# Conv-FFN up projection: order of the operand forms and of the seven products in the first block's second token half

A Trainium2 kernel in Tile, reviewed for correctness before it was run.

## The reference

~~~python
import jax
import jax.numpy as jnp
from jax import lax
import numpy as np
D_MODEL = 1024
BATCH = 1
SEQ = 1024
DEPTH = 2
N_META = 16
NORM_EPS = 1e-6
SSM_D_INNER = 2 * D_MODEL
SSM_HEAD_DIM = 64
SSM_HEADS = SSM_D_INNER // SSM_HEAD_DIM
SSM_GROUPS = 4
SSM_HEADS_PER_GROUP = SSM_HEADS // SSM_GROUPS
SSM_STATE = 128
SSM_CONV = 4
SSM_CHUNK = 256
SSM_CONV_DIM = SSM_D_INNER + 2 * SSM_GROUPS * SSM_STATE
SSM_IN_DIM = SSM_D_INNER + SSM_CONV_DIM + SSM_HEADS
SB_HEAD_DIM = 64
SB_HEADS = D_MODEL // SB_HEAD_DIM
SB_WIDTH = SB_HEADS * SB_HEAD_DIM
SB_Q_BLOCK = 128
D_FF = 256 * ((8 * D_MODEL // 3 + 255) // 256)
FFN_CONV = 3
kernel_name = 'hybrid_ssd_stickbreaking_yoco'
def _rmsnorm(x, g):
    x32 = x.astype(jnp.float32)
    y = x32 * lax.rsqrt(jnp.mean(x32 * x32, axis=-1, keepdims=True) + NORM_EPS)
    return (y * g.astype(jnp.float32)).astype(x.dtype)
def _causal_dwconv(x, w, bias):
    width = w.shape[0]
    L = x.shape[1]
    xp = jnp.pad(x, ((0, 0), (width - 1, 0), (0, 0)))
    y = xp[:, 0:L] * w[0] + bias
    for k in range(1, width):
        y = y + xp[:, k:k + L] * w[k]
    return y
def _ssd_mixer(u, w_in, conv_w, conv_b, dt_bias, a_log, d_skip, gate_g, w_out):
    b, L, _ = u.shape
    G, E, P, N, Q = SSM_GROUPS, SSM_HEADS_PER_GROUP, SSM_HEAD_DIM, SSM_STATE, SSM_CHUNK
    f32 = jnp.float32
    z, xbc, dt_raw = jnp.split(u @ w_in, [SSM_D_INNER, SSM_D_INNER + SSM_CONV_DIM], axis=-1)
    xbc = jax.nn.silu(_causal_dwconv(xbc, conv_w, conv_b))
    xs, b_in, c_in = jnp.split(xbc, [SSM_D_INNER, SSM_D_INNER + G * N], axis=-1)
    dt = jax.nn.softplus(dt_raw.astype(f32) + dt_bias.astype(f32))
    a = -jnp.exp(a_log.astype(f32))
    pf = (-N_META) % Q
    pe = (-(pf + L)) % Q
    nc = (pf + L + pe) // Q
    def to_chunks(t, tail):
        return jnp.pad(t, ((0, 0), (pf, pe), (0, 0))).reshape((b, nc, Q) + tail)
    x_c = to_chunks(xs, (G, E, P)).astype(f32)
    b_c = to_chunks(b_in, (G, N)).astype(f32)
    c_c = to_chunks(c_in, (G, N)).astype(f32)
    dt_c = to_chunks(dt, (G, E))
    xdt = x_c * dt_c[..., None]
    a_cs = jnp.cumsum(jnp.transpose(dt_c * a.reshape(G, E), (0, 3, 4, 1, 2)), axis=-1)
    causal = jnp.tril(jnp.ones((Q, Q), dtype=bool))
    decay_in = jnp.exp(jnp.where(causal, a_cs[..., :, None] - a_cs[..., None, :], -jnp.inf))
    cb = jnp.einsum('bclgn,bcsgn->bgcls', c_c, b_c)
    y_diag = jnp.einsum('bgcls,bgecls,bcsgep->bclgep', cb, decay_in, xdt)
    decay_to_end = jnp.exp(a_cs[..., -1:] - a_cs)
    chunk_states = jnp.einsum('bclgn,bgecl,bclgep->cbgepn', b_c, decay_to_end, xdt)
    chunk_decay = jnp.moveaxis(jnp.exp(a_cs[..., -1]), -1, 0)
    def step(state, inp):
        s_new, d = inp
        return state * d[..., None, None] + s_new, state
    _, prev_states = lax.scan(step, jnp.zeros((b, G, E, P, N), f32), (chunk_states, chunk_decay))
    y_off = jnp.einsum('bclgn,cbgepn,bgecl->bclgep', c_c, prev_states, jnp.exp(a_cs))
    y = (y_diag + y_off).reshape(b, nc * Q, SSM_D_INNER)[:, pf:pf + L]
    y = y + (xs.reshape(b, L, SSM_HEADS, P).astype(f32) * d_skip.astype(f32)[:, None]).reshape(b, L, SSM_D_INNER)
    hg = (y * jax.nn.silu(z.astype(f32))).reshape(b, L, G, SSM_D_INNER // G)
    hg = hg * lax.rsqrt(jnp.mean(hg * hg, axis=-1, keepdims=True) + NORM_EPS)
    hg = hg.reshape(b, L, SSM_D_INNER) * gate_g.astype(f32)
    return hg.astype(u.dtype) @ w_out
def _stick_breaking_attention(q, k, v):
    b, L, H, Dh = q.shape
    lp = -(-L // SB_Q_BLOCK) * SB_Q_BLOCK
    pad = ((0, 0), (0, lp - L), (0, 0), (0, 0))
    q, k, v = jnp.pad(q, pad), jnp.pad(k, pad), jnp.pad(v, pad)
    scale = Dh ** -0.5
    outs = []
    for i in range(lp // SB_Q_BLOCK):
        t0, t1 = i * SB_Q_BLOCK, (i + 1) * SB_Q_BLOCK
        logits = jnp.einsum('bthd,bshd->bhts', q[:, t0:t1], k[:, :t1]).astype(jnp.float32) * scale
        t_idx = t0 + jnp.arange(SB_Q_BLOCK)[:, None]
        s_idx = jnp.arange(t1)[None, :]
        visible = s_idx < t_idx
        log_keep = jnp.where(visible, jax.nn.log_sigmoid(-logits), 0.0)
        later = lax.cumsum(log_keep, axis=3, reverse=True) - log_keep
        log_w = jnp.where(visible, jax.nn.log_sigmoid(logits) + later, -jnp.inf)
        w = jnp.exp(log_w).astype(v.dtype)
        outs.append(jnp.einsum('bhts,bshd->bthd', w, v[:, :t1]))
    return jnp.concatenate(outs, axis=1)[:, :L]
def _conv_ffn(u, w_up, conv_w, conv_b, w_down):
    h = _causal_dwconv(u @ w_up, conv_w, conv_b)
    g, val = jnp.split(h, 2, axis=-1)
    return (jax.nn.silu(g) * val) @ w_down
def setup_inputs(seed: int = 0) -> dict:
    key = jax.random.key(seed)
    ks = jax.random.split(key, 32)
    n_a = DEPTH // 2
    n_b = DEPTH - n_a
    f32 = jnp.float32
    def nrm(k, shape, scale):
        return jax.random.normal(k, shape, f32) * scale
    def gain(k, shape):
        return 1.0 + 0.02 * jax.random.normal(k, shape, f32)
    dt0 = jnp.exp(jax.random.uniform(ks[6], (n_a, SSM_HEADS), f32, np.log(1e-3), np.log(1e-1)))
    dt_bias = dt0 + jnp.log(-jnp.expm1(-dt0))
    return {
        'x': jax.random.normal(ks[0], (BATCH, SEQ, D_MODEL), f32),
        'meta_tokens': nrm(ks[1], (N_META, D_MODEL), 1.0),
        'ssd_norm': gain(ks[2], (n_a, D_MODEL)),
        'ssd_w_in': nrm(ks[3], (n_a, D_MODEL, SSM_IN_DIM), D_MODEL ** -0.5),
        'ssd_conv_w': nrm(ks[4], (n_a, SSM_CONV, SSM_CONV_DIM), SSM_CONV ** -0.5),
        'ssd_conv_b': nrm(ks[5], (n_a, SSM_CONV_DIM), 0.02),
        'ssd_dt_bias': dt_bias,
        'ssd_a_log': jnp.log(jax.random.uniform(ks[7], (n_a, SSM_HEADS), f32, 1.0, 16.0)),
        'ssd_d_skip': jax.random.uniform(ks[8], (n_a, SSM_HEADS), f32, 0.5, 1.5),
        'ssd_gate_norm': gain(ks[9], (n_a, SSM_D_INNER)),
        'ssd_w_out': nrm(ks[10], (n_a, SSM_D_INNER, D_MODEL), SSM_D_INNER ** -0.5),
        'kv_norm': gain(ks[11], (D_MODEL,)),
        'w_kv': nrm(ks[12], (D_MODEL, 2 * SB_WIDTH), D_MODEL ** -0.5),
        'sb_norm': gain(ks[13], (n_b, D_MODEL)),
        'sb_w_q': nrm(ks[14], (n_b, D_MODEL, SB_WIDTH), D_MODEL ** -0.5),
        'sb_w_o': nrm(ks[15], (n_b, SB_WIDTH, D_MODEL), SB_WIDTH ** -0.5),
        'ffn_norm': gain(ks[16], (DEPTH, D_MODEL)),
        'ffn_w_up': nrm(ks[17], (DEPTH, D_MODEL, 2 * D_FF), D_MODEL ** -0.5),
        'ffn_conv_w': nrm(ks[18], (DEPTH, FFN_CONV, 2 * D_FF), FFN_CONV ** -0.5),
        'ffn_conv_b': nrm(ks[19], (DEPTH, 2 * D_FF), 0.02),
        'ffn_w_down': nrm(ks[20], (DEPTH, D_FF, D_MODEL), D_FF ** -0.5),
        'final_norm': gain(ks[21], (D_MODEL,)),
    }
def reference(x, meta_tokens, ssd_norm, ssd_w_in, ssd_conv_w, ssd_conv_b, ssd_dt_bias, ssd_a_log,
              ssd_d_skip, ssd_gate_norm, ssd_w_out, kv_norm, w_kv, sb_norm, sb_w_q, sb_w_o,
              ffn_norm, ffn_w_up, ffn_conv_w, ffn_conv_b, ffn_w_down, final_norm):
    b = x.shape[0]
    n_a = DEPTH // 2
    h = jnp.concatenate([jnp.broadcast_to(meta_tokens[None], (b, N_META, D_MODEL)).astype(x.dtype), x], axis=1)
    L = h.shape[1]
    k_shared = None
    v_shared = None
    for layer in range(DEPTH):
        if layer < n_a:
            h = h + _ssd_mixer(_rmsnorm(h, ssd_norm[layer]), ssd_w_in[layer], ssd_conv_w[layer],
                               ssd_conv_b[layer], ssd_dt_bias[layer], ssd_a_log[layer],
                               ssd_d_skip[layer], ssd_gate_norm[layer], ssd_w_out[layer])
        else:
            if layer == n_a:
                kv = _rmsnorm(h, kv_norm) @ w_kv
                k_shared, v_shared = jnp.split(kv.reshape(b, L, 2, SB_HEADS, SB_HEAD_DIM), 2, axis=2)
                k_shared, v_shared = k_shared[:, :, 0], v_shared[:, :, 0]
            j = layer - n_a
            q = (_rmsnorm(h, sb_norm[j]) @ sb_w_q[j]).reshape(b, L, SB_HEADS, SB_HEAD_DIM)
            o = _stick_breaking_attention(q, k_shared, v_shared).reshape(b, L, SB_WIDTH)
            h = h + o @ sb_w_o[j]
        h = h + _conv_ffn(_rmsnorm(h, ffn_norm[layer]), ffn_w_up[layer], ffn_conv_w[layer],
                          ffn_conv_b[layer], ffn_w_down[layer])
    return _rmsnorm(h, final_norm)[:, N_META:]
_drawn_inputs = setup_inputs
def setup_inputs(seed=0):
    import zlib
    import numpy as np
    out = dict(_drawn_inputs(seed))
    spreads = {}
    factors = {'ssd_gate_norm': 3.409,
     'kv_norm': 6.223,
     'sb_norm': 8.0,
     'ffn_norm': 3.678,
     'ffn_conv_b': 3.706,
     'final_norm': 2.754}
    for name, (base, spread) in spreads.items():
        noise = np.random.default_rng([zlib.crc32(name.encode()), seed]).standard_normal(out[name].shape)
        drawn = base * np.exp(spread * noise) if base else spread * noise
        out[name] = jnp.asarray(drawn.astype(out[name].dtype))
    for name, factor in factors.items():
        out[name] = (out[name] * factor).astype(out[name].dtype)
    return out
~~~

## The kernel before

This version passed the check below.

Parts that the change does not touch are left out, as marked.

~~~python
from contextlib import ExitStack
from itertools import cycle, islice
import concourse.bass as bass
import concourse.tile as tile
from concourse import mybir
from concourse._compat import with_exitstack
F32 = mybir.dt.float32
F32R = mybir.dt.float32r
AF = mybir.ActivationFunctionType
ALU = mybir.AluOpType
P = 128
D = 1024
KD = D // P
META = 16
SEQ = 1024
L = META + SEQ
EPS = 1e-6
CB = 116
CH = [(c * CB, min(CB, L - c * CB)) for c in range(9)]
TT = [(0, 348), (348, 348), (696, 344)]
TW = 352
QW = 1056
HALO = 4
NQ = 28
NFT = 6
HB = 2
FW = 264
# ... lines 28 to 39 left out
FFN = Tokens(0, 0), Tokens(META, HB)
GROUPS = 4
GH = 8
HEADS = GROUPS * GH
DI = 2048
ST = 128
FF = 2816
KF = FF // P
PAIRS = 8
SMB, LGB = 3, 2
NPOOL = 3
DT0 = 0
LAG = 2
BEHIND = 5
VISITS = (0, 1, 2), (3, 4, 5), (6, 7), (8,)
NW = 8
SUMS = ((6, 1), (3, 6), (7, 6), (3, 5), (5, 7)), ((4, 7), (2, 1))
LPOOL = ((2, 2), (2, 4), (2, 6), (2, 7))
XB, SQD = 9, (1, 4, 7)
SCALE = 0.125
SHARES = (3,) + 8 * (2,), 2 * (4, 3, 3) + (3, 3, 3), 3 * (4, 3, 3), (3,) + 7 * (2,) + (3,)
PIECE = 256
LOADS = {(1, 0): (0, 1), (2, 0): (2, 3), (2, 1): (4, 5), (2, 2): (6, 7)}
ADDS = {(1, 2): (0,), (1, 3): (1,), (2, 1): (2,), (2, 2): (3, 4), (2, 3): (5, 6), (2, 4): (7,)}
_PAR = {}
# ... lines 65 to 72 left out
NPAR = _n
# ... lines 74 to 84 left out
class Trunk:
    def __init__(self, ctx, tc, a):
        self.tc, self.nc, self.a = tc, tc.nc, a
        nc = self.nc
        self.cp = ctx.enter_context(tc.tile_pool(name="cp", bufs=1))
        self.qp = ctx.enter_context(tc.tile_pool(name="qp", bufs=NQ))
        self.tmps = ctx.enter_context(tc.tile_pool(name="up", bufs=8))
        self.wp = ctx.enter_context(tc.tile_pool(name="wp", bufs=3))
        self.mp = ctx.enter_context(tc.tile_pool(name="mp", bufs=2, space=bass.MemoryType.PSUM))
        self.sp = ctx.enter_context(tc.tile_pool(name="sp", bufs=SMB, space=bass.MemoryType.PSUM))
        self.dp = ctx.enter_context(tc.tile_pool(name="dp", bufs=1, space=bass.MemoryType.DRAM))
# ... lines 96 to 103 left out
    def Q(self, s, dt=F32):
        return self.qp.tile([P, QW], dt, tag="Q", name=self.nm(s))
    def tmp(self, s):
        return self.tmps.tile([P, TW], F32, tag="U", name=self.nm(s))
    def mm(self, s="mm"):
        return self.mp.tile([P, 512], F32, tag="mm", name=self.nm(s))
    def sm(self, s="sm"):
        return self.sp.tile([P, 512], F32, tag="sm", name=self.nm(s))
    def lg(self, s="lg"):
        return self.lp.tile([P, 512], F32, tag="lg", name=self.nm(s), bufs=LGB)
    def lg2(self, s="lg"):
        return self.lp.tile([P, 2, 512], F32, tag="lg", name=self.nm(s), bufs=1)
    def two_banks(self):
        return self.tc.tile_pool(name="lp", bufs=1, space=bass.MemoryType.PSUM)
    def ex(self, s="ex"):
        return self.sp.tile([P, 512], F32, tag="ex", name=self.nm(s), bufs=1)
    def small(self, s):
        return self.cp.tile([P, 4], F32, tag=s, name=self.nm(s), bufs=4)
# ... lines 122 to 126 left out
    def consts(self):
        nc, cp = self.nc, self.cp
        self.params = cp.tile([P, NPAR], F32, tag="params", name="params")
        self.first = cp.tile([P, KD], F32, tag="first", name="first")
        nc.gpsimd.dma_start(self.first, self.a["params"][:, :KD])
        self.ident = cp.tile([P, P], F32, tag="ident", name="ident")
# ... lines 133 to 135 left out
        self.one = cp.tile([P, 1], F32, tag="one", name="one")
        nc.vector.memset(self.one, 1.0)
        self.ones = cp.tile([P, P], F32, tag="ones", name="ones")
        nc.vector.memset(self.ones, 1.0)
        self.eps = cp.tile([P, 1], F32, tag="eps", name="eps")
        nc.vector.memset(self.eps, EPS)
        self.half_eps = cp.tile([P, 1], F32, tag="half_eps", name="half_eps")
        nc.vector.memset(self.half_eps, -0.5 * EPS)
        self.zero = cp.tile([P, HALO], F32, tag="zero", name="zero")
        nc.vector.memset(self.zero, 0.0)
        self.past = cp.tile([P, CB], F32, tag="past", name="past")
# ... lines 147 to 149 left out
    def load_w(self, src, n, gain=None, out=None):
        nc = self.nc
        w32 = self.wp.tile([P, 1024], F32, tag="w32", name=self.nm("w32"))
# ... lines 153 to 157 left out
        wh, wl = out or [self.wp.tile([P, 1024], F32R, tag=t, name=self.nm(t)) for t in ("wh", "wl")]
# ... lines 159 to 161 left out
    def behind(self, ins, other, reason):
        if other is not None:
            nosync = mybir.DependencyInfo(mybir.DependencyClass.NoSync, mybir.DependencyReason.DATA)
            self.tc.add_manual_dep(ins.ins, other.ins.name, nosync, reason=reason)
    def mm3(self, out, wh, wl, uh, ul, first, last, joins=False, tie=None):
        mm = self.nc.tensor.matmul
        self.behind(mm(out, wh, uh, start=first, stop=False, skip_group_check=joins), tie, "behind the sums of squares")
# ... lines 169 to 184 left out
    def ln_exp(self):
        self.tc.keep_in_program_order(self.nc.scalar.preload_act_table_set("natural_log_exp_and_others"))
    def rstd(self, accs, n, width, y=None, table=True):
        nc = self.nc
        if table:
# ... lines 190 to 232 left out
    def norm(self, h, j, u):
        s0, n = TT[j]
        if u is None:
            u = [(self.Q("uh", F32R), self.Q("ul", F32R)) for _ in range(KD)] + [self.rp.tile([P, QW], F32, tag="r", name=self.nm("r"))]
# ... lines 237 to 246 left out
    def scaled_project(self, w, u, j, q=None, bank=None):
# ... lines 248 to 251 left out
        return q
    def parts(self, t, u, s0, n, g, eng=None):
        nc = self.nc
        h, l = (x[:, HALO + s0 : HALO + s0 + n] for x in u)
# ... lines 256 to 278 left out
    def load_x(self, pool, mx, first):
        nc, a = self.nc, self.a
        H = HEADS
        ss = self.cp.tile([P, 9], F32, tag="ss0", name="ss0")
        nc.vector.memset(ss, 1.0)
        self.ln_exp()
        r9 = mx.tile([P, 3, 3], F32, tag="r9", name="r9")
        self.meta_d = self.dp.tile([KD, P, META], F32, tag="meta_d", name="meta_d")
        xs = []
        def load(c):
            t0, n = CH[c]
            xt = pool.tile([P, D], F32, tag="x", name=self.nm("x"), bufs=XB)
# ... lines 291 to 298 left out
        w32 = self.wp.tile([P, 1024], F32, tag="w32", name="w32_0")
        nc.sync.dma_start(w32, first)
        w0 = [self.wp.tile([P, 1024], F32R, tag=t, name=self.nm(t)) for t in ("wh", "wl")]
        wdt = self.wp.tile([P, 1024], F32, tag="w32", name="wdt")[:, : KD * H]
# ... lines 303 to 310 left out
        G = 3 * H
# ... lines 312 to 316 left out
        def square(c, tie):
            n = CH[c][1]
            t = self.wp.tile([P, D], F32, tag="wl", name=self.nm("junk"))
# ... lines 320 to 325 left out
        heads = mx.tile([P, 2, H], F32, tag="heads", name="heads")
        nc.gpsimd.dma_start(heads.rearrange("p i h -> p (i h)"), a["heads"].to_broadcast([P, 2 * H]))
        def factors(j, i, n):
            self.token_rstd(ss[:, 3 * j + i : 3 * j + i + n], CB, n, y=r9[:, i : i + n, j])
        def scale(c, parts, tie=None):
            n = CH[c][1]
            r = r9[:n, c % 3 : c % 3 + 1, c // 3]
# ... lines 333 to 424 left out
    def spill(self, rows, name):
        d = self.dp.tile([len(rows), P, L], F32, tag=name, name=name)
# ... lines 427 to 432 left out
    def fetch(self, src, s, t=None, front=0):
# ... lines 434 to 437 left out
        return t
    def accumulate(self, h, f, s0, n, w, ks, front=0, bank=None, base=0, new=False):
        ps = (bank or (self.ex if f % 3 == 2 else self.mm))("acc")
        c, o = slice(s0 - base, s0 - base + n), slice(front + s0, front + s0 + n)
# ... lines 442 to 450 left out
    def dt_path(self, ps, heads, cp):
        nc, a = self.nc, self.a
        H, C = HEADS, 9 * HEADS
        aneg = heads[:, 1]
        G = 3 * H
# ... lines 456 to 462 left out
        self.cols = cp.tile([P, 3, 9, H], F32, tag="cols", name="cols")
        R = slice(0, CB), slice(0, C)
# ... lines 465 to 491 left out
        self.cd = cp.tile([P, 9, H], F32, tag="cd", name="cd")
# ... lines 493 to 496 left out
        self.acs_d = self.dp.tile([9, H, CB], F32, tag="acs_d", name="acs_d")
        self.ea_d = self.dp.tile([9, H, CB], F32, tag="ea_d", name="ea_d")
# ... lines 499 to 530 left out
    def gate_group(self, u, g, x, acc, later):
        nc = self.nc
        tt = nc.vector.tensor_tensor
        def block(q):
            def tile(w, j):
# ... lines 536 to 540 left out
                later(j, lambda: product(j, z))
            def product(j, z):
                s0, n = TT[j]
                xq = x[q][:, s0 : s0 + n]
# ... lines 545 to 583 left out
    def settle(self):
# ... lines 585 to 587 left out
        for f in todo:
            f()
    def stream(self, blocks, w0=None, late=False):
        calls = {}
        todo = []
# ... lines 593 to 612 left out
    def ssd_decays(self, g, ct, c, pool):
# ... lines 614 to 617 left out
        dk = pool.tile([P, 1024], F32, tag="D", name=self.nm("D"))
# ... lines 619 to 622 left out
        if c:
            ce = pool.tile([P, GH * CB], F32, tag="E", name=self.nm("E"), bufs=2)
# ... lines 625 to 635 left out
    def ssd_front(self, g, x, bt, ct, c, dk, pool):
# ... lines 637 to 643 left out
        if c < 8:
            nc.tensor.transpose(pcb[:n, P : 2 * P], bt[:, t0:e], self.ident)
        nc.tensor.matmul(pcb[:n, :n], bt[:, t0:e], ct[:, t0:e], start=True, stop=True)
        px = self.lg("px")
        for q in range(4):
# ... lines 649 to 651 left out
        if c < 8:
            bk = pool.tile([P, P], F32, tag="bk", name=self.nm("bk"), bufs=2)
            nc.scalar.activation(bk[:n], pcb[:n, P : 2 * P], AF.Copy)
        cbm = pool.tile([P, CB], F32, tag="cbm", name=self.nm("cbm"), bufs=2)
        tt(cbm[:n, :n], pcb[:n, :n], self.past[:n, :n], op=ALU.mult)
        xdt = pool.tile([P, GH, 64], F32, tag="xdt", name=self.nm("xdt"), bufs=2)
        tt(xdt[:n], px, self.cols[:n, 0, cc, h0 : h0 + GH].unsqueeze(2).to_broadcast([n, GH, 64]), op=ALU.mult)
        tt(dk, dk, cbm[:n, :n].unsqueeze(1).to_broadcast([n, GH, n]), op=ALU.mult)
        if c < 8:
            xde = pool.tile([P, GH, 64], F32, tag="xde", name=self.nm("xde"), bufs=2)
            pieces(nc.gpsimd, xde[:n], xdt[:n], self.cols[:n, 2, cc, h0 : h0 + GH].unsqueeze(2).to_broadcast([n, GH, 64]), ALU.mult)
        return xdt, xde, bk
    def ssd_back(self, g, x, c, dk, ce, xdt, xde, bk, states, pool):
# ... lines 665 to 670 left out
        if c < 8:
            ps = self.lg("S")
            nc.tensor.matmul(ps, bk[:n], xde[:n].rearrange("p h d -> p (h d)"), start=True, stop=True)
            psv = ps.rearrange("p (h d) -> p h d", h=GH)
            if c == 0:
                new = pool.tile([P, GH, 64], F32, tag="state", name=self.nm("state"), bufs=2)
# ... lines 677 to 680 left out
        for i in range(GH):
            q, r = i // 2, 64 * (i % 2)
            y = py[r : r + 64, q * CB : q * CB + n]
            nc.tensor.matmul(y, xdt[:n, i, :], dk[:, i, :], start=True, stop=c == 0)
            if c:
                nc.tensor.matmul(y, state[:, i, :], ce[:, i, :], start=False, stop=True)
        for q in range(4):
            nc.vector.scalar_tensor_tensor(x[q][:, t0:e], x[q][:, t0:e], self.par("d_skip", 4 * g + q),
                                           py[:, q * CB : q * CB + n], op0=ALU.mult, op1=ALU.add)
        scaled = None
        if c < 7:
            scaled = pool.tile([P, GH, 64], F32, tag="state", name=self.nm("state"), bufs=2)
# ... lines 693 to 695 left out
    def mixer(self, mx):
        with self.tc.tile_pool(name="start", bufs=3) as pool:
# ... lines 698 to 700 left out
            rows = [[] for _ in range(4)]
            group = self.stream(self.in_group(u, 0, rows[0]), w0, True)
            for _ in range(3):
                next(group)
                next(front)
            next(dt)
        with self.tc.tile_pool(name="ssd", bufs=3) as pool:
# ... lines 708 to 710 left out
            self.ms_d, self.gr_d = (self.dp.tile([3, L], F32, tag=t, name=t) for t in ("ms_d", "gr_d"))
# ... lines 712 to 730 left out
            E = mybir.EngineType
            with self.tc.manual_schedule(engines={E.PE, E.DVE, E.Activation, E.Pool}):
                ahead = self.ssd_decays(0, rows[0][5], 0, pool)
                dk, ce = next(ahead)
                for g in range(GROUPS):
# ... lines 736 to 738 left out
                    for c in range(9):
# ... lines 740 to 742 left out
                        for _ in ahead:
                            pass
                        begun = False
                        ops = self.ssd_front(g, x, bt, ct, c, dk, pool)
                        now = dk, ce
                        for _ in range(sum(share[: c + 1]) - given):
                            next(work)
                            if not begun:
                                begun = True
                                nxt = (g, ct, c + 1) if c < 8 else (g + 1, rows[g + 1][5], 0) if g < 3 else None
                                ahead = self.ssd_decays(*nxt, pool) if nxt else iter([(None, None)])
# ... lines 754 to 790 left out
    def out_proj(self, y3, yd, ops, pool):
# ... lines 792 to 795 left out
        for g in range(3):
            if g:
                r = self.rp.tile([P, QW], F32, tag="r", name=self.nm("r"))
# ... lines 799 to 804 left out
            for f in range(KD):
                w = self.load_w(a["w_out_f"][g, f], 4 * P)
                if g == 0:
                    h[f] = self.Q("h")
                    self.nc.gpsimd.tensor_copy(h[f][:, :HB], self.zero[:, :HB])
                for k in LOADS.get((g, f), ()):
                    rows[k] = self.load_rows(k)
                for s0, n in TT:
                    self.accumulate(h, f, s0, n, lambda i, f: (w[0][:, i * P : i * P + P], w[1][:, i * P : i * P + P]), ops, HB, next(banks), new=g == 0)
                for k in ADDS.get((g, f), ()):
                    self.add_rows(h[k], rows.pop(k))
        half = lambda x: [self.split_half(y3[q][:, L // 2 * x : L // 2 * (x + 1)], "y") for q in range(4)]
# ... lines 817 to 821 left out
    def enter_ffn(self, layer, h, last, pool):
        nc, g = self.nc, FFN[layer]
        FN, S = g.tile, g.half
        r = self.rp.tile([P, QW], F32, tag="r", name=self.nm("r"))
        if not g.lead:
            nc.gpsimd.tensor_copy(r[:, :HB], self.zero[:, :HB])
        d = self.dp.tile([KD, P, g.n], F32, tag=f"hm{layer}", name=f"hm{layer}")
# ... lines 829 to 854 left out
        def form_tiles():
# ... lines 856 to 860 left out
            def wide():
                wide = [(self.Q("bh", F32R), self.Q("bl", F32R)) for _ in range(KD // 4)]
                for x in wide[1]:
                    nc.gpsimd.memset(x.bitcast(F32)[:, HB + 2 * FN : 2 * FW], 0.0)
                both = [tuple(x[:, k % 2 * 2 * FW : k % 2 * 2 * FW + HB + 2 * FN] for x in wide[k // 2]) for k in range(KD // 2)]
                out[1] = [tuple(x[:, : HB + FN] for x in hl) for hl in both]
                out[5] = [tuple(x[:, FN :] for x in hl) for hl in both]
                return both
            return out, own, wide
        def store(j, m=1):
# ... lines 871 to 881 left out
        def first(sums):
            yield
            nc.tensor.matmul(ms[0][:, : g.span(0)[1]], self.ones, sums, start=True, stop=True)
            factors(0)
            yield
# ... lines 887 to 898 left out
    def square_row(self, ms, h, f, s0, n, m):
# ... lines 900 to 907 left out
        if m - 1 <= f and m < KD:
            self.last_ms = self.nc.tensor.matmul(ms[:, :n], self.ones, q, start=f == m - 1, stop=f == KD - 1, skip_group_check=True)
    def ft(self, pool, s="ft"):
        return pool.tile([P, 2 * FW], F32, tag="ft", name=self.nm(s), bufs=NFT)
    def forms(self, layer, h, r, t, tiles, pool):
        nc, gain, FN = self.nc, f"ffn_norm{layer}", FFN[layer].tile
        N, N2 = HB + FN, HB + 2 * FN
        K = range(KD // 2)
        out, own, wide = tiles
        s = slice(2 * FN * t, 2 * FN * t + N2)
        new = slice(s.start + HB * t, s.stop)
        b1, b2 = [h[k][:, s] for k in K], [h[k + KD // 2][:, s] for k in K]
        b11, b12, b21, b22 = [[b[:, c] for b in rows] for rows in (b1, b2) for c in (slice(0, N), slice(FN, N2))]
        def product(ks, part):
            c = slice(new.start, s.start + N) if part == 0 else slice(s.start + N, new.stop)
            for k in ks:
                nc.vector.scalar_tensor_tensor(h[k][:, c], h[k][:, c], self.par(gain, k), r[:, c], op0=ALU.mult, op1=ALU.mult)
        last = [None, None]
        def parts(hls, xs):
            for hl, x in zip(hls, xs):
                hi = nc.scalar.activation(hl[0], x, AF.Copy)
                low = nc.vector.tensor_tensor(hl[1], x, hl[0].bitcast(F32), op=ALU.subtract)
                if t:
                    self.behind(hi, last[0], "behind the factors and the form in front")
                    self.behind(low, last[1], "behind the form in front")
                    last[:] = hi, low
            self.last_high, self.last_low = hi, low
        def two(x):
            return x[:, : 2 * FW].rearrange("p (k c) -> p k c", c=FW)[:, :, :N]
        def form(i, xs, joint=False):
            hl = own(i)
            if joint:
                parts([tuple(two(x[:, 2 * FW * m :]) for x in hl) for m in range(2)], [two(x) for x in xs])
            else:
                parts(out[i], rows(xs) if i else xs)
        def rows(xs):
            return [x[:, FW * m : FW * m + N] for x in xs for m in range(2)]
        def columns(tiles, xs, c):
            return [tuple(x[:, c] for x in hl) for hl in tiles], [x[:, c] for x in xs]
        def minus(xs, ys, place=None):
            place = place or [self.ft(pool) for _ in range(KD // 4)]
            for o, x, y in zip(rows(place), xs, ys):
                nc.vector.tensor_tensor(o, x, y, op=ALU.subtract)
            return place
        product(K, 0)
        if t:
            product(range(KD // 2, KD), 0)
            form(0, b11)
            last[0] = self.after_factors
            yield
            both = wide()
            product(K, 1)
            yield
            parts(*columns(both, b2, slice(0, N)))
            t1 = minus(b12, b11)
            product(range(KD // 2, KD), 1)
            yield
            t2 = minus(b22, rows(t1))
        else:
            yield
            form(0, b11)
            product(range(KD // 2, KD), 0)
            yield
            both = wide()
            parts(*columns(both, b2, slice(0, N)))
            yield
            product(K, 1)
            yield
            product(range(KD // 2, KD), 1)
            yield
            t1 = minus(b12, b11)
            t2 = minus(b22, rows(t1))
        yield
        form(2, t2, not t)
        yield
        form(3, t1, not t)
        yield
        parts(*columns(both, b2, slice(N, N2)))
        yield
        t3 = minus(b22, b12)
        form(4, t3, True)
        yield
        form(6, minus(b21, rows(t2), t2), True)
        yield
    def up_weights(self, layer, b, pool):
        nc, a = self.nc, self.a
        H = D // 2
        tt = lambda out, x, y, op: pieces(nc.gpsimd, out, x, y, op)
        g, v = (self.wp.tile([P, 1024], F32, tag="w32", name=self.nm("w32")) for _ in range(2))
        nc.sync.dma_start(g, a["w_up"][layer, b])
        nc.sync.dma_start(v, a["w_up"][layer, KF + b])
        x, y = (pool.tile([P, QW], F32, tag="x32", name=self.nm("x32"), bufs=2) for _ in range(2))
        def parts(t, n, own, place=None):
            p, tags = (pool, ("fh", "fl")) if own else (self.wp, ("wh", "wl"))
            hi, lo = place or [p.tile([P, 1024], F32R, tag=tag, name=self.nm(tag)) for tag in tags]
            high = nc.scalar.activation(hi[:, :n], t, AF.Copy)
            if b == 1 and not own and n == D:
                self.behind(high, self.after_factors, "behind the factors")
                for c in (slice(0, n // 2), slice(n // 2, n)):
                    self.first_low = nc.vector.tensor_tensor(lo[:, c], t[:, c], hi[:, c].bitcast(F32), op=ALU.subtract)
                    self.behind(self.first_low, self.last_low, "behind the forms")
            else:
                if b == 1:
                    self.behind(high, self.last_high, "behind the forms")
                tt(lo[:, :n], t, hi[:, :n].bitcast(F32), op=ALU.subtract)
            return hi, lo
        f1 = parts(g, D, False)
        yield
        tt(x[:, :H], v[:, :H], v[:, H:], op=ALU.add)
        tt(x[:, H:D], x[:, :H], g[:, :H], op=ALU.subtract)
        f2 = parts(x[:, :D], D, True)
        tt(y[:, :H], g[:, :H], v[:, :H], op=ALU.subtract)
        tt(y[:, H:D], g[:, H:], x[:, H:D], op=ALU.subtract)
        f3 = parts(y[:, :D], D, True)
        place = None
        if b == 0:
            f4 = self.wp.tile([P, 1024], F32R, tag="w32", name=self.nm("f4"))
            place = f4[:, :H], f4[:, H:]
        f4 = parts(v[:, H:], H, False, place)
        yield [(*f1, 0), (*f1, H), (*f2, H), (*f2, 0), (*f3, 0), (*f3, H), (*f4, 0)]
    def up(self, layer, w0, forms, rest, pool):
        nc = self.nc
        tt = nc.vector.tensor_tensor
        FN = FFN[layer].tile
        N = HB + FN
        cw, cb = f"ffn_conv_w{layer}", f"ffn_conv_b{layer}"
        d = self.dp.tile([KF, P, FFN[layer].n], F32, tag=f"g{layer}", name=f"g{layer}")
        def block(b, t, w, late=None, early=False):
            def product(i, ps, start=True):
                wh, wl, c0 = w[i]
                for k in range(KD // 2):
                    c = slice(c0 + k * P, c0 + k * P + P)
                    self.mm3(ps[:, :N], wh[:, c], wl[:, c], *forms[t][0][i][k], start and k == 0, k == KD // 2 - 1, not start, self.after_sums if late is not None and i and k == 0 else None)
                return ps
            def conv(x, i, c):
                o = self.tmp("c")
                self.conv(x, o[:, :FN], FN, 3, HB, lambda q: self.par(cw, (KF * i + b) * 3 + q), self.par(cb, KF * i + b), tie=self.first_low if early or late is not None else None)
                if i == 0:
                    nc.scalar.activation(o[:, :FN], o[:, :FN], AF.Silu)
# ... lines 1047 to 1055 left out
            def value():
                if late is not None:
                    self.behind(add(p5, p5, u3), self.first_low, "behind the forms")
                made.update(v1=conv(v1, 1, 1))
            add = lambda o, x, y: tt(o[:, :N], x[:, :N], y[:, :N], op=ALU.add)
            made = {}
            run = (lambda f: f()) if late is None else late.append
            pair = lambda own: [self.tmp("p") for _ in range(2)] if own else [f[:, i : i + N] for f in [self.ft(pool)] for i in (0, FW)]
            s1, s2 = pair(early)
            x = product(0, self.mm("p"))
            p1 = copy(x, s1)
            yield
            if early:
                product(1, x, False)
                yield
            y = product(2, self.sm("p"))
            add(y, y, p1)
            u2 = copy(y, s2)
            yield
            s3, s4 = pair(late is not None)
            z = product(3, (self.ex if next(turn) else self.lg)("p"))
            p5 = copy(z, s3)
            add(z, z, u2)
            yield
            if early:
                product(5, z, False)
                gate()
                yield
            else:
                product(1, x, False)
                run(gate)
                yield
            product(4, y, False)
            if early:
                add(p5, p5, y)
                v1 = p5
            elif late is None:
                add(x, p5, y)
                v1 = x
            else:
                u3, v1 = copy(y, s4), p5
            run(value)
            if not early:
                yield
                product(5, z, False)
            run(lambda: done(conv(z, 0, 1), made["v1"], 2 * t + 1))
            yield
            product(6, y, False)
            run(lambda: done(made["g0"], conv(y, 1, 0), 2 * t))
            yield
        turn = cycle((0, 0, 1))
        for b in range(KF):
            made = second if b == 1 else self.up_weights(layer, b, pool)
            w = list(made)[-1] if b else w0
            late = [] if b == 0 else None
            s, t = block(b, 0, w, late), block(b, 1, w, early=b == 0)
            if b:
                for _ in zip(s, t):
                    pass
            else:
                next(rest)
                for n, _ in enumerate(s):
                    next(rest, None)
                    for _ in range({3: 1, 5: 2, 6: 1}.get(n, 0)):
                        next(t)
                for _ in rest:
                    pass
                second = self.up_weights(layer, 1, pool)
                next(second)
                while late:
                    for f in late[:2]:
                        f()
                    del late[:2]
                    next(t, None)
                for _ in t:
                    pass
        return d
    def down(self, layer, gd, hd, pool, after, each=None):
        nc, a = self.nc, self.a
        FN, S, H = FFN[layer].tile, FFN[layer].half, D // 2
        wide = FFN[layer].wide
        tt = nc.vector.tensor_tensor
        pt = lambda out, x, y, op: pieces(nc.gpsimd, out, x, y, op)
        ADD, SUB = ALU.add, ALU.subtract
        half = lambda j: slice(S - S * j, 2 * S - S * j)
        behind = self.behind
        lows, adds, copied, split = [], {}, [], []
        def behind_low(ins, n):
# ... lines 1144 to 1147 left out
        class Set:
# ... lines 1149 to 1154 left out
            def load_w(me, j, i):
                p, tag = next(me.tags)
                t = p.tile([P, QW if tag == "x32" else 1024], F32, tag=tag, name=self.nm("w"))[:, :D]
                nc.sync.dma_start(t.rearrange("p (q c) -> p q c", q=2), a["w_down"][layer, NW * i + me.k : NW * i + me.k + 2, :, H * j : H * j + H].rearrange("q p c -> p q c"))
                me.w[j, i] = t
            def operands(me, i):
                b, w = me.b, me.w
                b11, b12, b21, b22 = b[0, 0], b[0, 1], b[1, 0], b[1, 1]
                a11, a12, a21, a22 = w[0, 0], w[0, 1], w[1, 0], w[1, 1]
                a = {7: (a21, a11, a21, SUB), 6: (a21, a22, a21, SUB), 5: (a11, a11, a21, ADD), 3: (a21, a12, a21, SUB)}.get(i)
                b = {7: (b12, b22, b12, SUB), 6: (b11, b11, b12, ADD), 5: (b12, b22, b11, SUB), 4: (b11, b21, b11, SUB)}.get(i)
                for x, n in ((a, 2), (b, 1)):
                    if x:
                        d = tt(*x[:3], op=x[3])
                        behind_low(d, n)
                        if x is b and i == 4 and 5 in adds:
                            behind(d, adds[5][(me.k % 4 + 1) * len(adds[5]) // 4 - 1], "behind the sums of the product in front")
                        if i == 7:
                            behind(d, self.last_up, "behind the up projection")
                x, y = {1: (b11, a11), 7: (b12, a21), 6: (b11, a21), 5: (b12, a11), 3: (b22, a21), 4: (b11, a22), 2: (b21, a12)}[i]
                gh, gl = (pair(self.Q(z, F32R), QW // 2)[:, :, :S] for z in ("gh", "gl"))
                wh, wl = (self.wp.tile([P, 1024], F32R, tag=z, name=self.nm(z)) for z in ("wh", "wl"))
# ... lines 1177 to 1182 left out
        def part(ps, op, f, t, first):
            gh, gl, wh, wl = op
            for q in range(2):
                s0, n = wide[t]
                c, e = slice(q * H + f * P, q * H + f * P + P), slice(s0, s0 + n)
                self.mm3(ps[:, :n], wh[:, c], wl[:, c], gh[:, q, e], gl[:, q, e], first and q == 0, not first and q == 1)
        ahead, token_lows = None, []
        def sums():
            for todo in SUMS:
                for f in range(4):
                    for x, y in todo:
                        total = tt(acc[x, f], acc[x, f], acc[y, f], op=ADD)
                        behind(total, self.last_add, "behind the products")
                        if ahead:
                            behind(total, ahead, "behind the plain rows' low parts")
                        yield
        PRODUCTS = 1, 2, 7, 6, 5, 3, 4
        FIRST = ("g", 0, 0), ("w", 0, 0), ("g", 1, 0), ("w", 0, 1), ("g", 1, 1), ("g", 0, 1), ("w", 1, 0), ("w", 1, 1)
        NEXT = {5: FIRST[:2], 3: FIRST[2:4] + FIRST[6:7], 4: FIRST[4:6] + FIRST[7:]}
# ... lines 1202 to 1216 left out
        def add(i, f, t, ps, first):
# ... lines 1218 to 1221 left out
            else:
                self.last_add = tt(x, x, ps[:, :n], op=ADD)
                if not first:
                    adds.setdefault(i, []).append(self.last_add)
        rows = range(2 * NW, KF)
        ws, us = [], {}
        def fetch(b):
            w32 = self.wp.tile([P, 1024], F32, tag="w32", name=self.nm("w32"))
            nc.sync.dma_start(w32, a["w_down"][layer, b])
            return w32
        def weights(w32, hi, lo):
            high = nc.scalar.activation(hi, w32, AF.Copy)
            behind(high, copied[-1], "behind the copies in front")
            low = pt(lo, w32, hi.bitcast(F32), op=SUB)
            behind(low[0], split[-1], "behind the low parts in front")
            copied.append(high)
            split.append(low[-1])
# ... lines 1239 to 1255 left out
        own = lambda: (pool.tile([P, 1024], F32R, tag=z, name=self.nm(z)) for z in ("fh", "fl"))
        common = lambda: (self.wp.tile([P, 1024], F32R, tag=z, name=self.nm(z)) for z in ("wh", "wl"))
# ... lines 1258 to 1266 left out
        for m in range(0, len(plan), 2):
# ... lines 1268 to 1278 left out
            for x in range(2):
# ... lines 1280 to 1282 left out
                if last and i == 4 and not x:
# ... lines 1284 to 1286 left out
                    weights(fetch(rows[2]), *(pool.tile([P, QW], F32R, tag="x32", name=self.nm(z))[:, :D] for z in ("wh", "wl")))
# ... lines 1288 to 1327 left out
    def heads(self, u, p, pool):
        nc, a = self.nc, self.a
        class Pair:
# ... lines 1331 to 1333 left out
            def load(me, kind):
# ... lines 1335 to 1340 left out
                w32 = self.wp.tile([P, 1024], F32, tag="w32", name=self.nm("w32"))
                nc.sync.dma_start(w32, src)
                if kind == "v":
                    me.v = pool.tile([P, 9, P], F32, tag="v", name=self.nm("v"), bufs=2)
# ... lines 1345 to 1347 left out
                def parts():
                    me.w[kind] = wh, wl = [self.wp.tile([P, 1024], F32R, tag=t, name=self.nm(t)) for t in ("wh", "wl")]
                    nc.scalar.activation(wh, w32, AF.Copy)
                    pieces(nc.gpsimd, wl, w32, wh.bitcast(F32), ALU.subtract)
                def some(k0):
                    if k0 == 0:
                        me.w[kind] = [self.wp.tile([P, 1024], F32R, tag=t, name=self.nm(t)) for t in ("wh", "wl")]
                    for k in range(k0, k0 + KD // 2):
# ... lines 1356 to 1358 left out
                        nc.vector.scalar_tensor_tensor(wl, w, g, wh.bitcast(F32), op0=ALU.mult, op1=ALU.subtract)
                return [lambda: some(0), lambda: some(KD // 2)] if p else [scale, parts]
            def half(me, kind, j, h, bank=None, parts=2):
                s0, n = TT[j]
                size = KD // parts
                if h == 0:
                    me.ps[kind, j] = (bank or self.mm)("pj")
# ... lines 1366 to 1368 left out
                for k in range(size * h, size * h + size):
                    self.mm3(ps[:, :n], wh[:, k * P : k * P + P], wl[:, k * P : k * P + P], u[k][0][:, o:e], u[k][1][:, o:e], k == 0, k == KD - 1)
                if h < parts - 1:
                    return []
                del me.ps[kind, j]
# ... lines 1374 to 1382 left out
            def key(me, j, t):
                s0, n = TT[j]
                c = slice(s0, s0 + n)
                lo, x, y = self.tmp("klo"), *me.ks
                nc.scalar.activation(x[:, c], t[:, :n], AF.Copy)
# ... lines 1388 to 1391 left out
            def stack(me, j, q):
                n = TT[j][1]
                out = []
                for a, own in enumerate((slice(0, 64), slice(64, P))):
                    t = self.Q("qs", F32R) if j else pool.tile([P, 2 * TW], F32R, tag="qs", name=self.nm("qs"), bufs=2)
                    hi, lo = (t[:, i * TW : i * TW + n] for i in range(2))
                    nc.scalar.activation(hi[own], q[own, :n], AF.Copy)
                    out.append((t, hi, lo))
                for a, own in enumerate((slice(0, 64), slice(64, P))):
                    t, hi, lo = out[a]
                    nc.vector.tensor_tensor(lo[own], q[own, :n], hi[own].bitcast(F32), op=ALU.subtract)
                    both = t[:, : 2 * TW].bitcast(F32).rearrange("p (i c) -> p i c", i=2)[:, :, :n]
                    nc.sync.dma_start(both[64 - 64 * a : P - 64 * a], both[own])
                me.qd[j] = [x[1:] for x in out]
            def place(me):
# ... lines 1407 to 1417 left out
    def token_factors(self, r, pool):
        nc = self.nc
        self.rt = [pool.tile([P, 9], F32, tag=f"rt{x}", name=self.nm("rt"), bufs=1) for x in range(3)]
# ... lines 1421 to 1429 left out
    def weigh(self, i, jj, qd, ks, prev, pool):
# ... lines 1431 to 1435 left out
        kp = pool.tile([P, 2, TW], F32, tag="kp", name=self.nm("kp"), bufs=3)
        bt = pool.tile([P, 2, TW], F32, tag="bt", name=self.nm("bt"), bufs=4)
# ... lines 1438 to 1476 left out
    def values(self, p, visit, wt, v, o, od):
# ... lines 1478 to 1485 left out
        for x, c in enumerate(order):
            t0 = max(c - first, 0) * CB
            q, r = divmod(c, each)
            for a in range(2):
                nc.tensor.matmul(po[64 * a : 64 * a + 64, t0:n], v[: CH[c][1], c, 64 * a : 64 * a + 64], wt[a][q][: CH[c][1], r, t0:n],
                                 start=x == 0, stop=x == last, skip_group_check=True)
        hi, lo = (x[:, c0 : c0 + n] for x in o)
        nc.scalar.activation(hi.bitcast(F32R), po[:, :n], AF.Copy)
# ... lines 1494 to 1497 left out
    def attention(self, u, pool, hd):
        od = self.dp.tile([PAIRS, 2, P, L], F32, tag="o_d", name="o_d")
# ... lines 1500 to 1509 left out
        def flush(n):
# ... lines 1511 to 1515 left out
            if len(turns) > n:
                p, i, jj, bt = turns.pop(0)
                visit = next(v for v in VISITS if i in v)
                if (p, visit) not in wts:
                    wts[p, visit] = self.weight_tiles(visit)
                self.turn(i, jj, bt, wts[p, visit], visit[0])
# ... lines 1522 to 1584 left out
    def o_blocks(self, hd, od):
# ... lines 1586 to 1589 left out
        def fetch_w(f):
            ws[f] = self.wp.tile([P, 1024], F32, tag="w32", name=self.nm("w32"))
            nc.sync.dma_start(ws[f][:, : K * P], a["w_o_f"][f][:, : K * P])
        def parts(f):
            w32 = ws[f][:, : K * P]
            wh, wl = (self.wp.tile([P, 1024], F32R, tag=t, name=self.nm(t))[:, : K * P] for t in ("wh", "wl"))
# ... lines 1596 to 1648 left out
    def finish(self, h, j):
        if j == 0:
            self.gfin = self.wp.tile([P, D], F32, tag="w32", name="gfin")
# ... lines 1652 to 1677 left out
    def finish_last(self):
        nc = self.nc
        FN = FFN[1].tile
# ... lines 1681 to 1721 left out
    def run(self, ctx):
# ... lines 1723 to 1725 left out
        with tc.tile_pool(name="mx", bufs=1) as mx:
            y3, yd, y0 = self.mixer(mx)
        self.rp = ctx.enter_context(tc.tile_pool(name="rp", bufs=1))
        with front, tc.tile_pool(name="ff0", bufs=2) as pool:
            d, *forms = self.out_proj(y3, yd, y0, pool)
            g = self.up(0, *forms, pool)
            h1 = self.dp.tile([KD, P, L], F32, tag="h1_d", name="h1_d")
# ... lines 1733 to 1739 left out
        with self.two_banks() as self.lp, tc.tile_pool(name="att", bufs=2) as pool:
            E = mybir.EngineType
            with tc.manual_schedule(engines={E.PE, E.DVE, E.Activation, E.Pool}):
                od, blocks = self.attention(u, pool, h1)
        with self.two_banks() as self.lp, tc.tile_pool(name="ff1", bufs=2) as pool:
# ... lines 1745 to 1785 left out
def kernel(**inputs):
# ... lines 1787 to 1791 left out
    a = {k: nc.dram_tensor(f"in_{k}", v.shape, mybir.dt.from_np(v.dtype), kind="ExternalInput").ap() for k, v in arrays.items()}
    a["out"] = nc.dram_tensor("out_0", (SEQ, D), F32, kind="ExternalOutput").ap()
# ... lines 1794 to 1798 left out
~~~

## The change

The first block of the up projection overlaps the second half's operand forms (`forms` with `t` = 1) with the seven Strassen-Winograd style products of both halves. The change makes the fourth form ahead of the last columns of the wide tiles in that half, and runs product 4 ahead of product 5 in the early block to match. Product 3 of the early block is issued one turn sooner. The gate and the first value convolution can then start earlier, while the arithmetic stays the same.

~~~diff
--- before.py
+++ after.py
@@ -981,13 +981,16 @@
         form(2, t2, not t)
         yield
         form(3, t1, not t)
         yield
-        parts(*columns(both, b2, slice(N, N2)))
+        if not t:
+            parts(*columns(both, b2, slice(N, N2)))
+            yield
+        form(4, minus(b22, b12), True)
         yield
-        t3 = minus(b22, b12)
-        form(4, t3, True)
-        yield
+        if t:
+            parts(*columns(both, b2, slice(N, N2)))
+            yield
         form(6, minus(b21, rows(t2), t2), True)
         yield
     def up_weights(self, layer, b, pool):
         nc, a = self.nc, self.a
@@ -1077,11 +1080,9 @@
             p5 = copy(z, s3)
             add(z, z, u2)
             yield
             if early:
-                product(5, z, False)
                 gate()
-                yield
             else:
                 product(1, x, False)
                 run(gate)
                 yield
@@ -1094,11 +1095,10 @@
                 v1 = x
             else:
                 u3, v1 = copy(y, s4), p5
             run(value)
-            if not early:
-                yield
-                product(5, z, False)
+            yield
+            product(5, z, False)
             run(lambda: done(conv(z, 0, 1), made["v1"], 2 * t + 1))
             yield
             product(6, y, False)
             run(lambda: done(made["g0"], conv(y, 1, 0), 2 * t))
@@ -1115,9 +1115,9 @@
             else:
                 next(rest)
                 for n, _ in enumerate(s):
                     next(rest, None)
-                    for _ in range({3: 1, 5: 2, 6: 1}.get(n, 0)):
+                    for _ in range({3: 1, 5: 3}.get(n, 0)):
                         next(t)
                 for _ in rest:
                     pass
                 second = self.up_weights(layer, 1, pool)
~~~

## The check

The check is the build for the chip, then a run in the instruction-level simulator with its race detector on. The run must end, and the outputs must be finite and agree with the reference within bounds. The ways it can end:

A. it passes
B. a data race: two accesses to the same memory (SBUF, PSUM or DRAM) that nothing orders, a PSUM bank conflict among them
C. a semaphore race: a wait that different increments can meet, or an increment or clear that is not ordered with a wait and can change what the wait sees
D. deadlock or hang: instructions wait on each other for ever, whether the build finds the cycle, the simulator stops, or the run times out
E. NaN or inf turns up in an output or on the way
F. wrong values: finite, but they differ from the reference by more than the check allows
G. a read of memory that was never written or still holds another tile's data, or an access out of bounds
H. the build refuses the kernel: no space, an operand or instruction that the hardware rules do not allow, or a check of the builder such as low-precision accumulation
I. the chip stops the program with an error

## The review, before the run

**Yield counts.** The early block yielded seven times before: after products 0, 1, 2, 3, after 5 with the gate, after 4 with its convolutions, and after 6. It still yields seven times: after 0, 1, 2, 3, after the gate with 4 and the value, after 5, and after 6. `forms` with `t` = 1 keeps nine yields, and `t` = 0 is unchanged. Block `s` yields at n = 0..6. Four steps of `t` run inside the loop under both `{3: 1, 5: 2, 6: 1}` and `{3: 1, 5: 3}`. Step five, which holds `gate()`, therefore still comes after `next(second)`, so `self.first_low` is set before the early convolutions use it as their tie.

**Form before product.** Product 3 of `t` is now traced after seven advances of `rest` instead of eight. Form 3 is the sixth step of `forms` for `t` = 1, so `rest` may spend at most one advance ahead of that generator. The old code placed product 2 after seven advances and form 2 is step five, so it proves only that there are at most two. With two, `forms[t][0][3]` would not exist yet and the build would stop. One opening step for sums and factors fits, but those lines are not shown. This place deserves the least trust. Products 4, 5 and 6 are traced after `for _ in rest: pass`, so the swap of form 4 and the wide columns is safe for them.

**Wide tiles.** The moved `parts` writes columns N..N2 of tiles that `wide()` already allocated. Product 1 reads columns 0..N, which are disjoint. Product 5 reads from FN on, after both writes are traced. The inputs `b22`, `b12` and `b2` are not written after `product(..., 1)`, so swapping their readers is harmless.

**Manual order.** `last[:] = hi, low` still chains every form, with form 4 now ahead of the wide columns. `last_high` and `last_low` still end at form 6. No edge points backward.

**Q slots.** The order of first writes stays 0, wide, 2, 3, 4, 6, because the moved `parts` allocates nothing. Eight `h` tiles, fourteen for the first half and twelve through form 4 make 34 against 28 slots. The six extra slots come from forms 0, 2 and 3 of the first half. Products 0, 2 and 3 of `s` free those, and none of these waits on the second half.

**ft slots (6).** The early block's tile and the two tiles of form 4 keep their relative order whether `rest` opens with zero or one extra step, since both moved by one. At most t2 (2), form 4's difference (2) and the early tile (1) are live after form 3.

**U slots (8).** First writes are now: four `p` tiles, gate s, value s, gate t, value t, then z and y of `s`. That fills eight. The next four need the `p` slots, which are freed by the `add` calls and the value convolutions. Value t waits on product 4 of `t`, hence on form 4, and on no later convolution. There is no cycle.

**PSUM.** x uses `mm` (2), y uses `sm` (3), and both z tiles use `lg` (2), as before. Product 4 accumulates into `y` after `add(y, y, p1)` and `copy(y, s2)`; product 5 into `z` after `add(z, z, u2)`. The Trainium skill's PSUM page says VectorE writes leave the written bits alone, so joining products still add. `add(p5, p5, y)` has one PSUM input. Tile orders these accesses through its tracked dependencies.

**Numerics.** y = P2 + p1 + P4, v1 = p5 + y, z = P3 + u2 + P5, then y + P6. The terms and the order of additions within each output are unchanged. Blocks with b > 0 follow the same path as before.

Chances: A 82%, B 1%, C 1%, D 5%, E 1%, F 2%, G 2%, H 5%, I 1%.

Forecast: A

## The result

The version deadlocked.

~~~text
DeadlockException: Deadlock detected!
Tile w32_1218_9676 (needed by I-9678, InstDMACopy from kernel.py::1000) is waiting for a slot of tag 'w32' of pool 'wp' (bufs=3); all of that tag's slots are held by f4_1051_8353, w32_1180_9322, w32_1181_9323.
Tile p_1201_9443 (needed by I-9444, InstMatmult from kernel.py::168) is waiting for a slot of tag 'mm' of pool 'mp' (bufs=2); all of that tag's slots are held by p_1151_9084, p_1168_9188.
Tile bh_1173_9243 (needed by I-9245, InstActivation from kernel.py::928) is waiting for a slot of tag 'Q' of pool 'qp' (bufs=28); all of that tag's slots are held by bh_1083_8595, bh_1087_8626, bh_1089_8628, bh_1111_8795, bh_1115_8818, bh_1123_8872, bh_1127_8899, bh_1148_9073, bh_1152_9098, bh_1154_9100, bh_1164_9176, bh_1169_9215, bl_1084_8596, bl_1088_8627, bl_1090_8629, bl_1112_8796, bl_1116_8819, bl_1124_8873, bl_1128_8900, bl_1149_9074, bl_1153_9099, bl_1155_9101, bl_1165_9177, bl_1170_9216, h_837_7034, h_844_7085, h_851_7136, h_858_7187.
If the tiles on a line above must be live at the same time, raise bufs= for their tag or give some of them another tag.
  line 1794, in kernel: with tile.TileContext(nc, schedule_with_timeline_sim=True) as tc:
~~~

## The repair

A later version passed the same check. Against the failing version:

~~~diff
--- before.py
+++ after.py
@@ -976,26 +976,22 @@
             product(range(KD // 2, KD), 1)
             yield
             t1 = minus(b12, b11)
             t2 = minus(b22, rows(t1))
         yield
         form(2, t2, not t)
         yield
         form(3, t1, not t)
         yield
-        if not t:
-            parts(*columns(both, b2, slice(N, N2)))
-            yield
+        parts(*columns(both, b2, slice(N, N2)))
+        yield
         form(4, minus(b22, b12), True)
         yield
-        if t:
-            parts(*columns(both, b2, slice(N, N2)))
-            yield
         form(6, minus(b21, rows(t2), t2), True)
         yield
     def up_weights(self, layer, b, pool):
         nc, a = self.nc, self.a
         H = D // 2
         tt = lambda out, x, y, op: pieces(nc.gpsimd, out, x, y, op)
         g, v = (self.wp.tile([P, 1024], F32, tag="w32", name=self.nm("w32")) for _ in range(2))
         nc.sync.dma_start(g, a["w_up"][layer, b])
         nc.sync.dma_start(v, a["w_up"][layer, KF + b])
@@ -1072,57 +1068,63 @@
                 product(1, x, False)
                 yield
             y = product(2, self.sm("p"))
             add(y, y, p1)
             u2 = copy(y, s2)
             yield
             s3, s4 = pair(late is not None)
             z = product(3, (self.ex if next(turn) else self.lg)("p"))
             p5 = copy(z, s3)
-            add(z, z, u2)
-            yield
             if early:
+                yield
+                z = product(5, self.sm("p"))
+                add(z, z, u2)
+                yield
+                add(z, z, p5)
                 gate()
             else:
+                add(z, z, u2)
+                yield
                 product(1, x, False)
                 run(gate)
                 yield
             product(4, y, False)
             if early:
                 add(p5, p5, y)
                 v1 = p5
             elif late is None:
                 add(x, p5, y)
                 v1 = x
             else:
                 u3, v1 = copy(y, s4), p5
             run(value)
             yield
-            product(5, z, False)
+            if not early:
+                product(5, z, False)
             run(lambda: done(conv(z, 0, 1), made["v1"], 2 * t + 1))
             yield
             product(6, y, False)
             run(lambda: done(made["g0"], conv(y, 1, 0), 2 * t))
             yield
         turn = cycle((0, 0, 1))
         for b in range(KF):
             made = second if b == 1 else self.up_weights(layer, b, pool)
             w = list(made)[-1] if b else w0
             late = [] if b == 0 else None
             s, t = block(b, 0, w, late), block(b, 1, w, early=b == 0)
             if b:
                 for _ in zip(s, t):
                     pass
             else:
                 next(rest)
                 for n, _ in enumerate(s):
                     next(rest, None)
-                    for _ in range({3: 1, 5: 3}.get(n, 0)):
+                    for _ in range({3: 1, 5: 2, 6: 2}.get(n, 0)):
                         next(t)
                 for _ in rest:
                     pass
                 second = self.up_weights(layer, 1, pool)
                 next(second)
                 while late:
                     for f in late[:2]:
                         f()
                     del late[:2]
~~~

## Which parts matter

Each of these was run through the same check:

- only the part of the repair at lines 985 to 992 (from `if not t:`) of the failing version: deadlocked, as before
- only the part of the repair at lines 1081 to 1086 (from `add(z, z, u2)`) of the failing version: deadlocked, as before
- only the part of the repair at lines 1100 to 1100 (from `product(5, z, False)`) of the failing version: deadlocked, as before
- the repair without its part at lines 985 to 992 (from `if not t:`) of the failing version: deadlocked, as before
- the repair without its part at lines 1100 to 1100 (from `product(5, z, False)`) of the failing version: gave wrong values ("output 0 (1, 1024, 1024): relative error 2.472e-01 (under 2e-2 is asked for); farthest at (0, 805, 157): -5.292947769165039 for 2.202418327331543")
- the repair without its part at lines 1119 to 1119 (from `for _ in range({3: 1, 5: 3}.get(n, 0)):`) of the failing version: deadlocked, as before

## Why

**Q slots.** `form(4, minus(b22, b12), True)` of the second half cannot get its Q tile. I-9245 at line 928 is `hi = nc.scalar.activation(hl[0], x, AF.Copy)`. The waiting tile `bh_1173` is the thirteenth high tile.

- The first half needs seven pairs: form 0, two wide, and forms 2, 3, 4 and 6. That is 14 slots.
- These never come free during block 0, because `for b in range(KF)` calls `block(b, 0, ...)` and `block(b, 1, ...)` for all 22 blocks, and each reads `forms[t][0][i][k]`.
- The second half has already taken form 0 (2), wide (4), form 2 (2) and form 3 (2). That is 10.
- Four `h` tiles remain, and 14 + 10 + 4 = 28 = `NQ`.

Only the `h` tiles can give way. The last reader of `h[0..3]` in `forms` is form 4's `minus(b22, b12)`, which writes ft, so those four are already gone. By the code, the four left are `h[4..7]`. Their remaining readers in `forms` are the wide columns, `parts(*columns(both, b2, slice(N, N2)))`, and form 6's `minus(b21, rows(t2), t2)`.

**The cycle.** In the failing code, form 4 comes first and the wide columns second. `self.behind(hi, last[0], ...)` ties the wide columns behind form 4's copy.
- Form 4's first write (waiter, earlier in the code) waits for a slot held by `h[4..7]`.
- Those are released only after the wide columns (later in the code), which may not run before form 4.

In the old order the tie ran the other way. Form 6's `minus` has no tie, so it can move ahead and free `h[4..7]`.

**The other two lines are downstream.** Product 6 of `t` must still read `f4_1051`, and it needs form 6. The mm holders are the two block 0 `x` tiles. Their gates appear to wait through the tie on `self.first_low`, which is behind `self.last_low`; the gate's body is left out.

**The repair.** Lines 985 to 992 put the wide columns in front of form 4 again and remove this cycle. The repair without them deadlocked, so they are needed.

They deadlocked alone as well; that run's message is not shown. By the code, the order of the ft tiles explains it. With the old form order and `{3: 1, 5: 3}`, product 3 of `t` is traced at n = 5, before form 4 at n = 6, and `p5` takes an ft tile.
- Tiles of one tag are first written in code order, so form 4's two ft tiles come after the first write of `p5`, which needs product 3 and so form 3.
- Before form 2 of the second half the Q slots are full (14 + 6 + 8 `h` = 28), so forms 2 and 3 need the slots of `h[0..3]`, whose last reader in `forms` is form 4's difference.
- `h[4..7]` cannot help, because in this order the wide columns are tied behind form 3.

That closes a second cycle. Line 1119, `{3: 1, 5: 2, 6: 2}`, puts product 3 after form 4 again. The repair without it deadlocked, which agrees. Both lines are real cures: slots can now be released in an order that exists.

Line 1100 has no part in the deadlock. It keeps the early block from adding product 5 a second time, now that lines 1081 to 1086 compute it in its own bank. Without line 1100 the run gave 2.472e-01. Lines 1081 to 1086 alone still deadlocked.

**Not settled.** The repair without 1081 to 1086 was not run. Lines 985 to 992 with the old map `{3: 1, 5: 2, 6: 1}` on the failing block is a smaller candidate (not run).

## On a chip

The build stops, so no program reaches a chip. The cycle lies between tile slots and NoSync ordering edges, which the scheduler settles at build time; this rests on the tool message and the code. The checker is still right to object, because under these edges and slot counts no valid instruction order exists.

## The review in hindsight

The Q count reached the right sum, 34 against 28, and then went wrong: "The six extra slots come from forms 0, 2 and 3 of the first half. Products 0, 2 and 3 of `s` free those". It assumed that block 0 is the last reader of the forms. `for b in range(KF)` and `*forms[t][0][i][k]` show that all 22 blocks read them, so the extra slots can come only from `h`.

With that settled, the next question is who last reads each `h`. `b12` ends in form 4's difference. `b2` ends in the wide columns and in form 6's difference.

"The moved `parts` allocates nothing" is true but stops short, since that statement is needed to release `h[4..7]`.

"No edge points backward" looked at the `behind` edges alone. The cycle needs one `behind` edge and one slot wait, and the review never put the two together.

The ft remark that form 4's tiles and the early block's tile keep their order was right. The runs fit the reading that this order matters.

## What to carry to other kernels

When a statement moves in code with a tight slot count, ask what it releases as well as what it allocates, and find each tile's last reader over every trip of the outer loop. Then join the slot waits and the manual ordering edges in one graph: a later reader tied behind an earlier write that needs the slot it would free is a deadlock. Restoring one half of a paired reordering can expose a second cycle, as the run with only lines 985 to 992, read with the code, suggests.
